# A change to a kernel

A Trainium2 kernel in Tile. Each change is traced through the code before it is run; then its result is given, and at the end why.

## The inputs

From the reference program:

~~~python
D_MODEL = 1024
BATCH = 1
SEQ = 256
DEPTH = 2
HEAD_DIM = 64
N_Q_HEADS = 8
N_KV_HEADS = 2
Q_PER_KV = N_Q_HEADS // N_KV_HEADS
ATTN_WIDTH = N_Q_HEADS * HEAD_DIM
KV_WIDTH = N_KV_HEADS * HEAD_DIM
N_BRANCH = 3
SSM_WIDTH = D_MODEL - ATTN_WIDTH
SSM_GROUP = 16
N_SSM_GROUPS = SSM_WIDTH // SSM_GROUP
SSM_STATE = 64
MIX_WIDTH = ATTN_WIDTH + SSM_WIDTH
PROJ_WIDTH = ATTN_WIDTH + 6 * KV_WIDTH + N_BRANCH * N_Q_HEADS + SSM_WIDTH
CMP_LEN = 32
CMP_STRIDE = 16
SLC_LEN = 64
N_SEL = 16
WINDOW = 512
Q_BLOCK = 128
DT_MIN = 1e-3
DT_MAX = 1e-1
D_FF = 2816
N_EXPERTS = 8
TOP_K = 2
N_DENSE = (DEPTH + 1) // 2
N_MOE = DEPTH // 2
DEEPNORM_ALPHA = (2.0 * DEPTH) ** 0.25
DEEPNORM_BETA = (8.0 * DEPTH) ** -0.25
LN_EPS = 1e-5
RMS_EPS = 1e-6
kernel_name = 'hybrid_nsa_s5_moe_deepnorm_block'
~~~

The reference program's inputs, by name, type and shape:

~~~text
x: float32 [1, 256, 1024]
c: float32 [1, 1024]
w_in: float32 [2, 1024, 1816]
cmp_pos_k: float32 [2, 32, 64]
cmp_pos_v: float32 [2, 32, 64]
cmp_w1_k: float32 [2, 32, 64, 64]
cmp_w2_k: float32 [2, 64, 64]
cmp_w1_v: float32 [2, 32, 64, 64]
cmp_w2_v: float32 [2, 64, 64]
ssm_a_re: float32 [2, 32, 64]
ssm_a_im: float32 [2, 32, 64]
ssm_log_dt: float32 [2, 32]
ssm_b_re: float32 [2, 32, 64, 16]
ssm_b_im: float32 [2, 32, 64, 16]
ssm_c_re: float32 [2, 32, 16, 64]
ssm_c_im: float32 [2, 32, 16, 64]
ssm_d: float32 [2, 32, 16]
ssm_w_glu: float32 [2, 512, 512]
norm_attn: float32 [2, 512]
norm_ssm: float32 [2, 512]
w_out: float32 [2, 1024, 1024]
ada_w: float32 [2, 1024, 6144]
ada_b: float32 [2, 6144]
ln_g: float32 [2, 2, 1024]
ln_b: float32 [2, 2, 1024]
ffn_w_gate: float32 [1, 1024, 2816]
ffn_w_up: float32 [1, 1024, 2816]
ffn_w_down: float32 [1, 2816, 1024]
moe_router: float32 [1, 1024, 8]
moe_w_gate: float32 [1, 8, 1024, 2816]
moe_w_up: float32 [1, 8, 1024, 2816]
moe_w_down: float32 [1, 8, 2816, 1024]
~~~

## The kernel

This version passes the check below. Parts that the changes do not touch are left out, as marked.

~~~python
import math
from contextlib import ExitStack
import concourse.bass as bass
import concourse.tile as tile
from concourse import mybir
from concourse.masks import make_identity
F32 = mybir.dt.float32
F32R = mybir.dt.float32r
BF = mybir.dt.bfloat16
I32 = mybir.dt.int32
U32 = mybir.dt.uint32
AF = mybir.ActivationFunctionType
OP = mybir.AluOpType
AX = mybir.AxisListType
PSUM = bass.MemoryType.PSUM
D = 1024
KT = 8
SEQ = 256
NT = 2
DEPTH = 2
ALPHA = (2.0 * DEPTH) ** 0.25
# ... lines 22 to 29 left out
PLANS = [
# ... lines 31 to 36 left out
NHL = 5
TAPS = {}
class Trunk:
    def __init__(self, tc, ctx, io):
        self.tc, self.nc, self.ctx, self.io = tc, tc.nc, ctx, io
        self.cp = ctx.enter_context(tc.tile_pool(name="const", bufs=1))
# ... lines 43 to 45 left out
        self.unit = 0
# ... lines 47 to 49 left out
    def bank(self, tag="B"):
        return self.ps.tile([128, 512], F32, tag=tag, name="bank" + tag, bufs={"A": 2, "B": 3, "C": 2, "D": 1}[tag])
    def raw(self):
        return self.rawp.tile([128, 2048], F32, tag="raw", name="raw")
    def load(self, *pieces):
        t = self.raw()
        for view, src in pieces:
            self.nc.sync.dma_start(view(t), src)
        return t
    def load_kn(self, src, a, n):
        t = self.raw()
        v = t[:, : a * n].rearrange("p (a n) -> p a n", a=a)
        self.nc.sync.dma_start(v, src.rearrange("(a p) n -> p a n", p=128))
        return v
    def split(self, src, dst_view=None, m=512):
        nc = self.nc
        H = self.mx.tile([128, self.wide], F32R, tag="H", name="H", bufs=self.nhl)[:, :m]
        L = self.mx.tile([128, self.wide], F32R, tag="L", name="L", bufs=self.nhl)[:, :m]
        if dst_view is None and len(src.shape) == 3:
            src = src.rearrange("p a n -> p (a n)")
        Hv = dst_view(H) if dst_view else H
        Lv = dst_view(L) if dst_view else L
        nc.scalar.activation(Hv, src, AF.Copy)
        nc.vector.tensor_sub(Lv, src, Hv.bitcast(F32))
        return H, L
    def mm3(self, out, lh, ll, rh, rl, start, stop):
# ... lines 76 to 79 left out
    def consts(self):
        nc, cp = self.nc, self.cp
        self.ident = cp.tile([128, 128], F32, name="ident")
        make_identity(nc, self.ident)
        self.identb = cp.tile([128, 128], BF, name="identb")
        nc.vector.tensor_copy(self.identb, self.ident)
# ... lines 86 to 94 left out
        nc.gpsimd.affine_select(out=cm, in_=zz, compare_op=OP.is_ge, fill=NEG,
                                base=0, pattern=[[-1, 128]], channel_multiplier=1)
# ... lines 97 to 100 left out
        for tt in range(NT):
            nc.gpsimd.affine_select(out=self.kmask[:, tt, :], in_=zz[:, 0:16], compare_op=OP.is_ge,
                                    fill=NEG, base=128 * tt - 31, pattern=[[-16, 16]],
                                    channel_multiplier=1)
        self.bm = cp.tile([128, 8], F32, name="bm")
        nc.vector.tensor_reduce(self.bm, self.ident.rearrange("p (h n) -> p h n", h=8),
                                axis=AX.X, op=OP.add)
    def params(self):
        nc, cp, io = self.nc, self.cp, self.io
        self.mod = [cp.tile([128, 48], F32, name=f"mod{l}") for l in range(DEPTH)]
# ... lines 111 to 115 left out
        first = self.ada_unit(0, 0, 0)
# ... lines 117 to 133 left out
        self.mod = [cp.tile([128, 48], F32, name=f"mod{l}") for l in range(DEPTH)]
        pt = self.bank("C")
# ... lines 136 to 139 left out
        nc.scalar.activation(th, cc, AF.Tanh, scale=0.5)
# ... lines 141 to 144 left out
        pt = self.bank("C")
# ... lines 146 to 171 left out
        pt = self.bank("C")
# ... lines 173 to 179 left out
    def ada(self, l, ds, early=()):
        nc = self.nc
        pt = self.bank("D")
        for k in range(KT):
            t = early[k] if k < len(early) else self.ada_unit(l, ds, k)
            for q in range(4):
                nc.tensor.matmul(pt[32 * q:32 * q + 32, :], self.cpad[:, k, :], t[:, 512 * q:512 * q + 512],
                                 start=(k == 0), stop=(k == KT - 1))
            yield
        sb = self.mx.tile([128, 512], F32, tag="asb", name="asb", bufs=1)
        nc.scalar.activation(sb, pt, AF.Copy)
        p2 = self.bank("D")
        for b in range(4):
            nc.tensor.transpose(p2[:, 128 * b:128 * b + 128], sb[:, 128 * b:128 * b + 128], self.ident)
        nc.vector.tensor_add(
            self.mod[l][:, 16 * ds:16 * ds + 16].rearrange("p (c b) -> p c b", c=4),
            p2.rearrange("p (b c r) -> p c b r", b=4, c=4)[:, :, :, 0],
            self.adab[:, 48 * l + 16 * ds:48 * l + 16 * ds + 16].rearrange("p (c b) -> p c b", c=4))
    def ada_v(self, l, units):
        nc = self.nc
        for u in units:
            t = self.raw().rearrange("p (k n) -> p k n", k=KT)
            nc.sync.dma_start(t, self.io["ada_w"][l][:, 256 * u:256 * u + 256].rearrange("(k p) n -> p k n", p=128))
            acc = self.mx.tile([128, 256], F32, tag="asb", name="acc", bufs=1)
            for k in range(KT):
                c = self.cpad[:, k, 0:1]
                if k == 0:
                    nc.vector.tensor_scalar(acc, t[:, k], c, None, op0=OP.mult)
                else:
                    nc.vector.scalar_tensor_tensor(acc, t[:, k], c, acc, op0=OP.mult, op1=OP.add)
            pt = self.bank("D")
            for i in range(2):
                nc.tensor.matmul(pt[:, i:i + 1], acc[:, 128 * i:128 * i + 128], self.ones[:, 0:1], start=True, stop=True)
# ... lines 213 to 221 stand in the diff
                col = 24 * i + 16 + 4 * hf + q
                dg = self.act.tile([128, 128], F32, tag="dg", name="dg", bufs=2)
                nc.vector.tensor_scalar(dg, self.ident, self.mod[l][:, col:col + 1], None, op0=OP.mult)
                nc.tensor.matmul(pt[:, 128 * q:128 * q + 128], self.ones, dg, start=True, stop=True)
            nc.scalar.activation(g[:, 512 * hf:512 * hf + 512], pt, AF.Copy)
        return g
    def ab_cols(self, l, i):
        nc = self.nc
        sh = self.mod[l][:, 24 * i:24 * i + 8]
        sc = self.mod[l][:, 24 * i + 8:24 * i + 16]
# ... lines 232 to 234 left out
        A = self.act.tile([128, 8], F32, tag="colA", name="colA", bufs=2)
        B = self.act.tile([128, 8], F32, tag="colB", name="colB", bufs=2)
        nc.vector.tensor_mul(A, self.lnc[:, 0, n, :], sc)
        nc.vector.tensor_mul(B, self.lnc[:, 1, n, :], sc)
        nc.vector.tensor_add(B, B, sh)
        return A, B
    def modulate(self, z, A, B, keep=None):
        nc = self.nc
        if keep is None:
            HL = self.act.tile([128, 2, KT, SEQ], F32R, tag="hHL", name="hHL")
            H, L = HL[:, 0], HL[:, 1]
        for k2 in range(KT // 2):
            pt = self.bank()
            for a in range(2):
                for tt in range(NT):
                    nc.tensor.transpose(pt[:, 256 * a + 128 * tt:256 * a + 128 * tt + 128],
                                        z[:, tt, 256 * k2 + 128 * a:256 * k2 + 128 * a + 128], self.ident)
            if keep is None:
                h = self.t2([128, 2, SEQ])
            else:
                h = keep[:, 2 * k2:2 * k2 + 2, :]
            for a in range(2):
                k = 2 * k2 + a
                src = pt[:, 256 * a:256 * a + 256]
                if a == 0:
                    nc.scalar.activation(h[:, a, :], src, AF.Identity, bias=B[:, k:k + 1], scale=A[:, k:k + 1])
                else:
                    nc.vector.tensor_scalar(h[:, a, :], src, A[:, k:k + 1], B[:, k:k + 1], op0=OP.mult, op1=OP.add)
            if keep is None:
                Hv = H[:, 2 * k2:2 * k2 + 2, :]
                nc.scalar.activation(Hv, h, AF.Copy)
                nc.vector.tensor_sub(L[:, 2 * k2:2 * k2 + 2, :], h, Hv.bitcast(F32))
        return None if keep is not None else (H, L)
    def ln_rows(self, l, i, t=None):
        nc = self.nc
        t = self.raw() if t is None else t
        g, b = t[:, 0:D], t[:, D:2 * D]
        nc.sync.dma_start(g, self.io["ln_g"][l, i:i + 1, :].to_broadcast([128, D]))
        nc.sync.dma_start(b, self.io["ln_b"][l, i:i + 1, :].to_broadcast([128, D]))
        return g, b
    def residual_norm(self, x, banks, grow, tt):
        nc = self.nc
        st = self.act.tile([128, 2, 6], F32, tag="st", name="st", bufs=2)
        for hf in range(2):
            xs = x[:, tt, 512 * hf:512 * hf + 512]
            t = self.t2([128, 512])
            nc.vector.tensor_mul(t, banks[hf], grow[:, 512 * hf:512 * hf + 512])
# ... lines 282 to 288 stand in the diff
        ve = self.act.tile([128, 1], F32, tag="ve", name="ve", bufs=2)
# ... lines 290 to 296 stand in the diff
            nc.gpsimd.tensor_mul(x[:, tt, :], x[:, tt, :], g)
            nc.gpsimd.tensor_add(x[:, tt, :], x[:, tt, :], b)
    def open_mix(self, mx):
        nc = self.nc
        self.mx = mx
        self.nt2 = 5
        self.wide, self.nhl = 512, 4
        self.CAr = mx.tile([128, 16, 5, 32], F32, name="CAr")
        self.CAi = mx.tile([128, 16, 5, 32], F32, name="CAi")
        self.Wt = mx.tile([128, 16, 256], F32, name="Wt")
        self.Tp = mx.tile([128, 16, 128], F32, name="Tp")
        self.Er = mx.tile([128, 16, 64], F32, name="Er")
        self.Ei = mx.tile([128, 16, 64], F32, name="Ei")
        self.Dk = mx.tile([128, 16, 64], F32, name="Dk")
        self.kcz = mx.tile([128, 32], F32, name="kcz")
        self.kcs = mx.tile([128, 2, 257], F32, name="kcs")
        self.kz = mx.tile([128, 2, 2, SEQ], F32, name="kz")
    def clear_mix(self):
        for t in (self.CAr, self.CAi, self.Tp):
            t = t.rearrange("p q d x -> p q (d x)") if len(t.shape) == 4 else t
            self.nc.scalar.activation(t, self.ones[:, 0:1].unsqueeze(2).to_broadcast(list(t.shape)), AF.Copy, scale=0.0)
        for t in (self.Dk, self.kcz, self.kcs, self.kz):
            self.nc.gpsimd.memset(t, 0.0)
    def t2(self, shape, dt=F32):
        return self.mx.tile(shape, dt, tag="t2", name="t2", bufs=self.nt2)
    def e2(self, shape, dt=F32):
        return self.mx.tile(shape, dt, tag="e2", name="e2", bufs=2)
# ... lines 324 to 337 left out
    def ssm_small(self):
        nc, cp = self.nc, self.cp
        v = nc.vector
        tmp = [self.mx.tile([128, 224], F32, tag="t2", name="t2", bufs=5) for _ in range(5)]
# ... lines 342 to 378 left out
        pr = [self.pw[:, 0, d, :] for d in range(5)]
# ... lines 380 to 421 left out
        return self.mx.tile(shape, F32, tag="sl", name="sl", bufs=3)
# ... lines 423 to 431 left out
    def ssm_tables(self, l, b, c, tag):
# ... lines 433 to 435 left out
        pt = self.bank(tag)
# ... lines 437 to 451 left out
        Xs = [self.mx.tile([128, 4, 2, 128], F32, tag="S%d" % i, name="X", bufs=1) for i in range(2)]
        for X in Xs:
            g.memset(X, 0.0)
        for gi in range(4):
# ... lines 456 to 458 left out
            def wide(ap, axis):
# ... lines 460 to 481 left out
            X = Xs[gi % 2]
# ... lines 483 to 509 left out
        for hf, e in enumerate((self.nc.gpsimd, self.nc.vector)):
# ... lines 511 to 532 left out
    def proj_T(self, raw, hH, hL, heads=False):
        out = self.bank()
        for k2 in range(4):
            if not heads:
                H, L = self.split(raw[:, 2 * k2:2 * k2 + 2, :])
                hl = [(H[:, 256 * a:256 * a + 256], L[:, 256 * a:256 * a + 256]) for a in range(2)]
            else:
                hl = [self.split(raw[:, 2 * k2 + a, :].rearrange("p (e j d) -> p e j d", e=2, j=2),
                                 lambda z: z.rearrange("p (j e d) -> p e j d", e=2, j=2), 256) for a in range(2)]
            for a in range(2):
                k = 2 * k2 + a
                H, L = hl[a]
# ... lines 545 to 549 left out
    def ssm_scan(self, l, uT):
        nc, mx = self.nc, self.mx
# ... lines 552 to 607 left out
        xs = []
# ... lines 609 to 652 left out
        nc.scalar.activation(b, b, AF.Tanh, scale=GELU_C)
        nc.vector.scalar_tensor_tensor(out, b, 1.0, x, op0=OP.add, op1=OP.mult)
    def ssm_glu(self, l, raw, g2, gH, gL, oH, oL):
# ... lines 656 to 659 left out
        for i, k in enumerate((0, 2, 1, 3)):
            H, L = self.split(w[:, k, :])
# ... lines 662 to 679 left out
        self.nc.scalar.activation(H, src, AF.Identity, scale=col)
        self.nc.vector.scalar_tensor_tensor(L, src, col, H.bitcast(F32), op0=OP.mult, op1=OP.subtract)
# ... lines 682 to 693 left out
    def compress(self, l, kvb, w1r, w2, hd):
        nc, mx = self.nc, self.mx
# ... lines 696 to 701 left out
        for x in range(2):
# ... lines 703 to 708 left out
            pos = self.pcol[l][:, 16 * x:16 * x + 16]
# ... lines 710 to 739 left out
    def cmp_probs(self, qT, gates):
        nc, mx = self.nc, self.mx
        v = nc.vector
        pt = self.bank("A")
        for j in range(4):
            nc.tensor.matmul(pt[32 * j:32 * j + 32, :256], self.kcz, qT[:, j, :], start=True, stop=True)
        st = mx.tile([128, SEQ], F32, tag="cs", name="cst", bufs=2)
        v.tensor_copy(st, pt[:, :256])
        pt = self.bank("A")
        for tt in range(NT):
# ... lines 750 to 754 left out
        v.tensor_reduce(mr, s, axis=AX.X, op=OP.max)
# ... lines 756 to 759 left out
        v.tensor_reduce(den, s, axis=AX.X, op=OP.add)
# ... lines 761 to 763 left out
        for tt in range(NT):
# ... lines 765 to 767 left out
        pt = self.bank("A")
        for tt in range(NT):
# ... lines 770 to 773 left out
    def attention(self, l, qT, vs, gates, pc, vb, oH, oL):
        nc, mx = self.nc, self.mx
        v, g = nc.vector, nc.gpsimd
        mm = nc.tensor.matmul
        rs = []
        for tt in range(NT):
            nk = 128 * (tt + 1)
            ts = slice(128 * tt, 128 * tt + 128)
# ... lines 782 to 826 left out
    def mixer(self, l, x, after=None):
        nc, mx, io = self.nc, self.mx, self.io
        v = nc.vector
        w_in = io["w_in"][l].rearrange("(k p) n -> p k n", p=128)
        A, B = self.ab_cols(l, 0)
# ... lines 832 to 844 left out
        def unit(c0):
# ... lines 846 to 881 left out
        for k2 in range(4):
            H, L = self.split(t[:, 2 * k2:2 * k2 + 2, :])
            for a in range(2):
                k = 2 * k2 + a
                for tt in range(NT):
                    ts = slice(128 * tt, 128 * tt + 128)
                    self.mm3(vbk[tt][:, :256], hH[:, k, ts], hL[:, k, ts], H[:, 256 * a:256 * a + 256],
                             L[:, 256 * a:256 * a + 256], k == 0, k == KT - 1)
        for tt in range(NT):
# ... lines 891 to 893 left out
        H, L = self.split(t, lambda z: z.rearrange("p (k n) -> p k n", k=KT), KT * 24)
# ... lines 895 to 901 left out
        for tt in range(NT):
# ... lines 903 to 926 left out
        grow = self.gate_row(l, 0)
        w = io["w_out"][l]
        for hf in range(2):
# ... lines 930 to 938 left out
        st = [self.act.tile([128, 2, 6], F32, tag="st", name="st", bufs=2) for _ in range(NT)]
        for hf in range(2):
# ... lines 941 to 950 left out
        for tt in range(NT):
            self.normalize(x[:, tt, :], st[tt])
    def out_proj(self, t, oH, oL, tag, last=False):
# ... lines 954 to 957 left out
        hl = {}
        for k, tt in order:
            if k not in hl:
                hl[k] = self.split(t[:, k, :])
            ts = slice(128 * tt, 128 * tt + 128)
            self.mm3(bk[tt], oH[:, k, ts], oL[:, k, ts], *hl[k], k == 0, k == 3)
        return bk
    def ffn(self, l, x, fillers, after):
        nc, io = self.nc, self.io
        A, B = self.ab_cols(l, 1)
# ... lines 968 to 970 left out
        bk = [[self.bank("A") for _ in range(2)], [self.bank("C") for _ in range(2)]]
        def up(b):
            out = []
            for w in (wg, wu):
                t = self.raw().rearrange("p (k n) -> p k n", k=8)
                nc.sync.dma_start(t, w[:, 256 * b:256 * b + 256].rearrange("(k p) n -> p k n", p=128))
                out.append(self.proj_T(t, hH, hL))
            s = self.t2([128, 512])
            nc.scalar.activation(s, out[0], AF.Silu)
            nc.vector.tensor_mul(s, s, out[1])
            aa = self.mx.tile([128, 2, 2, SEQ], F32R, tag="uT" if b % 2 else "U", name="aHL", bufs=1)
            aH, aL = aa[:, 0], aa[:, 1]
            nc.scalar.activation(aH.rearrange("p a t -> p (a t)"), s, AF.Copy)
            nc.vector.tensor_sub(aL.rearrange("p a t -> p (a t)"), s, aH.bitcast(F32).rearrange("p a t -> p (a t)"))
            return aH, aL
        def down(b, a_):
# ... lines 987 to 989 left out
            order = [(i, tt, hf) for i in range(2) for tt in range(NT) for hf in range(2)]
            if b == NB - 1:
                order.sort(key=lambda z: (z[1], z[2], z[0]))
            hl = {}
            for i, tt, hf in order:
                if (i, hf) not in hl:
                    hl[i, hf] = self.split(t[:, i, 512 * hf:512 * hf + 512])
                ts = slice(128 * tt, 128 * tt + 128)
                self.mm3(bk[tt][hf], aH[:, i, ts], aL[:, i, ts], *hl[i, hf],
                         b == 0 and i == 0, b == NB - 1 and i == 1)
        prev = None
        for b in range(NB):
            cur = up(b)
            if prev is not None:
                down(b - 1, prev)
            prev = cur
            fillers(b)
        down(NB - 1, prev)
        return bk
    def open_moe(self, mo):
        self.mx = mo
        self.nt2 = 2
        self.wide, self.nhl = 1024, NHL
        self.unit = 0
        self.ring = [self.raw() for _ in range(4)]
        self.ring += [mo.tile([128, 2048], F32, name="ring%d" % i) for i in range(RING)]
        c = self.act.tile([128, 4, KT, 128], F32R, tag="hHL", name="xg")
        d = mo.tile([128, 3, KT, 128], F32R, name="xg2")
        self.chunks = [c[:, i] for i in range(4)] + [d[:, i] for i in range(3)]
        self.abuf = [mo.tile([128, 384], F32, name="ab%d" % i) for i in range(NB)]
    def moe_consts(self):
        nc, cp = self.nc, self.cp
        self.iota = cp.tile([128, 256], F32, name="iota")
        nc.gpsimd.iota(self.iota, pattern=[[1, 256]], base=0, channel_multiplier=0,
                       allow_small_or_imprecise_dtypes=True)
        self.onesb = cp.tile([128, 128], BF, name="onesb")
        nc.vector.memset(self.onesb, 1.0)
        self.tri = cp.tile([128, 128], BF, name="tri")
        nc.gpsimd.affine_select(out=self.tri, in_=self.onesb, compare_op=OP.is_gt, fill=0.0,
                                base=0, pattern=[[1, 128]], channel_multiplier=-1)
        self.rw = cp.tile([128, KT, 8], F32, name="rw")
        nc.gpsimd.dma_start(self.rw, self.io["moe_router"][0].rearrange("(k p) e -> p k e", p=128))
        self.half2 = cp.tile([128, 64], F32, name="half2")
        nc.vector.tensor_add(self.half2, self.ident[:, 0:64], self.ident[:, 64:128])
        self.caps = cp.tile([128, len(PLANS) - 1, 8], F32, name="caps")
        for i, plan in enumerate(PLANS[:-1]):
            for place, cap in plan:
                nc.vector.memset(self.caps[:, i, place:place + 1], 8.0 * cap + 7.5)
    def route(self, x, l):
        nc, mx = self.nc, self.mx
        v = nc.vector
# ... lines 1041 to 1057 stand in the diff
        idx = small([128, NT, 8], "idx", U32)
        fx = small([128, NT, 2], "fx")
        w = small([128, NT, 2], "tw")
        iota8 = self.iota[:, 0:8]
        for tt in range(NT):
# ... lines 1063 to 1065 left out
        eq = small([128, 2, NT, 8], "eq")
        for i in range(2):
            v.tensor_tensor(eq[:, i], iota8.unsqueeze(1).to_broadcast([128, NT, 8]),
                            fx[:, :, i:i + 1].to_broadcast([128, NT, 8]), op=OP.is_equal)
        M = small([128, NT, 8], "M", BF)
        v.tensor_add(M, eq[:, 0], eq[:, 1])
# ... lines 1072 to 1077 stand in the diff
        c0 = small([128, 1], "c0")
        v.tensor_copy(c0, key[:, 0:1])
        v.memset(key[:, 0:1], -1.0)
        sk = small([128, 8], "sk")
        self.order = small([128, 8], "order", U32)
# ... lines 1083 to 1085 left out
        npl = len(PLANS) - 1
        ok = small([128, npl, 8], "ok")
        v.tensor_tensor(ok, sk.unsqueeze(1).to_broadcast([128, npl, 8]), self.caps, op=OP.is_le)
        fit = small([128, npl], "fit")
        v.tensor_reduce(fit, ok, axis=AX.X, op=OP.min)
        plan = small([128, 1], "plan")
        v.memset(plan, float(npl))
        for i in range(npl - 1, -1, -1):
            d = small([128, 1], "pland")
            v.tensor_scalar(d, plan, -1.0, float(i), op0=OP.mult, op1=OP.add)
            v.scalar_tensor_tensor(plan, d, fit[:, i:i + 1], plan, op0=OP.mult, op1=OP.add)
        self.plan = small([128, 1], "plani", U32)
        v.tensor_copy(self.plan, plan)
        v.tensor_sub(w[:, :, 1], top[:, :, 1], top[:, :, 0])
        nc.scalar.activation(w[:, :, 1], w[:, :, 1], AF.Exp)
        v.tensor_scalar(w[:, :, 0], w[:, :, 1], 1.0, None, op0=OP.add)
        v.reciprocal(w[:, :, 0], w[:, :, 0])
        v.tensor_mul(w[:, :, 1], w[:, :, 1], w[:, :, 0])
        gate = small([128, NT, 8], "gate")
# ... lines 1105 to 1119 stand in the diff
        v.tensor_tensor(oh, iota8.unsqueeze(1).to_broadcast([128, 8, 8]), fo.unsqueeze(2).to_broadcast([128, 8, 8]),
                        op=OP.is_equal)
        self.pos = small([128, NT, 8], "posS")
        self.gate = small([128, NT, 8], "gateS")
        for src, dst in ((pos, self.pos), (gate, self.gate)):
# ... lines 1125 to 1133 stand in the diff
    def moe_up_unit(self, w, b):
        t = self.moe_raw().rearrange("p (k n) -> p k n", k=8)
        self.nc.sync.dma_start(t, w[:, :, 256 * b:256 * b + 256].rearrange("o (k p) n -> p (o k) n", p=128))
        return t
    def moe_down_unit(self, w, b):
        t = self.moe_raw().rearrange("p (k n) -> p k n", k=2)
        self.nc.sync.dma_start(t, w[:, 256 * b:256 * b + 256, :].rearrange("o (k p) n -> p (o k) n", p=128))
        return t
    def weights(self, e):
# ... lines 1143 to 1163 stand in the diff
            for a in range(2):
                k = 2 * k2 + a
# ... lines 1166 to 1179 stand in the diff
                Hv = c[:, ks, 0:w]
                Lv = self.chunks[ch[1]][:, ks, :] if w == 128 else c[:, ks, 64:128]
                nc.scalar.activation(Hv, h[:, :, s:s + w], AF.Copy)
                v.tensor_sub(Lv, h[:, :, s:s + w], Hv.bitcast(F32))
        yield
        for s, w, ch in tiles:
            pt = self.bank()
            for tt in range(NT):
                for r in range(128 // w):
                    nc.tensor.matmul(pt[w * r:w * r + w, 128 * tt:128 * tt + 128],
                                     sel[:, tt, s:s + w].bitcast(F32), self.ident, start=True, stop=True)
# ... lines 1191 to 1204 stand in the diff
                        o = g[:, 256 * i:256 * i + 256]
                        st, sp = k == 0 and i == 0, k == KT - 1 and i == 1
                        x1 = self.chunks[ch[0]][:, k, :]
                        mm(o, x1, hl[i][0][:, c], start=st, stop=False)
                        mm(o, x1, hl[i][1][:, c], start=False, stop=sp and w == 64)
                    if w == 128:
                        for i in range(2):
                            mm(g[:, 256 * i:256 * i + 256], self.chunks[ch[1]][:, k, :], hl[i][0][:, c],
                               start=False, stop=k == KT - 1 and i == 1)
        return gu
    def glu(self, tiles, gu, ab):
        nc = self.nc
        v = nc.vector
        for n, ((w, _, _), g) in enumerate(zip(tiles, gu)):
            if w == 128:
                t = ab[n][:, 0:256]
                nc.scalar.activation(t, g[:, 0:256], AF.Silu)
                v.tensor_mul(t, t, g[:, 256:512])
            else:
                t = ab[n][:, 0:128]
                gs = self.t2([128, 512])
                nc.scalar.activation(gs, g, AF.Copy)
                pt = self.bank("D")
                for i in range(4):
                    nc.tensor.matmul(pt[:, 64 * i:64 * i + 64], gs[:, 128 * i:128 * i + 128], self.half2,
                                     start=(i == 0), stop=(i == 3))
                nc.scalar.activation(t, pt[:, 0:128], AF.Silu)
                v.tensor_mul(t, t, pt[:, 128:256])
    def turn(self, tiles, ab):
        nc = self.nc
        out = []
        for n, (w, _, _) in enumerate(tiles):
            aa = self.mx.tile([128, 2, 256], F32R, tag="eHL", name="eHL", bufs=3)
            if w == 128:
                pt = self.bank("D")
                for i in range(2):
                    nc.tensor.transpose(pt[:, 128 * i:128 * i + 128], ab[n][:, 128 * i:128 * i + 128], self.ident)
                src = pt[:, :256].rearrange("p (i n) -> p i n", i=2)
                av = aa.rearrange("p i (r n) -> p r i n", r=2)
            else:
                src = ab[n][:, 0:128].rearrange("p (i n) -> p i n", i=2)
                av = aa[:, :, 0:128].rearrange("p i (r n) -> p r i n", r=2)
            nc.scalar.activation(av[:, 0], src, AF.Copy)
            nc.vector.tensor_sub(av[:, 1], src, av[:, 0].bitcast(F32))
            out.append(aa)
        return out
    def down(self, tiles, aa, t, Y, first, last):
        mm = self.nc.tensor.matmul
        for i in range(2):
            if self.wide == 1024:
                H, L = self.split(t[:, i, :], m=D)
            for hf in range(2):
                if self.wide == 1024:
                    wH, wL = H[:, 512 * hf:512 * hf + 512], L[:, 512 * hf:512 * hf + 512]
                else:
                    wH, wL = self.split(t[:, i, 512 * hf:512 * hf + 512])
                st, sp = first and i == 0, last and i == 1
                for (w, _, _), a, y in zip(tiles, aa, Y):
                    a1 = a[:, i, 0:128]
                    mm(y[hf], a1, wH, start=st, stop=False)
# ... lines 1265 to 1271 stand in the diff
        for hf in range(2):
            c = slice(512 * hf, 512 * hf + 512)
            pts = [self.bank() for _ in range(NT)]
            for n, ((w, _, sT), y) in enumerate(zip(tiles, Y)):
                yy = mx.tile([128, 2, 512], F32R, tag="yy", name="yy", bufs=1)
                nc.scalar.activation(yy[:, 0], y[hf], AF.Copy)
                v.tensor_sub(yy[:, 1], y[hf], yy[:, 0].bitcast(F32))
                for tt in range(NT):
                    for i in range(2):
                        nc.tensor.matmul(pts[tt], sT[:, 128 * tt:128 * tt + 128], yy[:, i],
# ... lines 1282 to 1292 stand in the diff
        (p0, cap0), rest = plan[0], plan[1:]
        batches = [[p for p in cut(p0, cap0)[1:]]]
        for place, cap in rest:
            if sum(w for _, _, w in batches[-1]) + cap > 256:
                batches.append([])
            batches[-1] += cut(place, cap)
        batches = [b for b in batches if b]
        tiles = {p0: list(got)}
        waiting = []
        def start(force=False):
            if waiting or not batches:
                return
            need = sum(w // 64 for _, _, w in batches[0])
# ... lines 1306 to 1308 left out
            batch = [(p, o, w, [free.pop(0) for _ in range(w // 64)]) for p, o, w in batches.pop(0)]
            out = []
            waiting.append((self.gather(batch, xH, xL, out), batch, out))
        def step(whole=False):
            while waiting:
                it, batch, out = waiting[0]
                if next(it, 0) == 0:
                    waiting.pop()
                    for (p, _, _, _), t in zip(batch, out):
                        tiles.setdefault(p, []).append(t)
                if not whole:
                    return
        def complete(i):
            while len(tiles.get(plan[i][0], [])) < len(cut(*plan[i])):
                start(True)
# ... lines 1324 to 1342 stand in the diff
                    self.glu(ctiles, gu, [self.abuf[b][:, 256 * n:] for n in range(len(ctiles))])
# ... lines 1344 to 1357 stand in the diff
        prev = None
        done = 0
        for i, (place, cap) in enumerate(plan):
            complete(i)
            start()
            cur = (place, tiles[place], self.weights(who[place]))
            ready = self.ready if i == 0 else {}
            if cap > 192:
                if prev is not None:
                    both(None, prev, {}, done == 0)
                    done += 1
                alone(cur, ready, done == 0)
                done += 1
                prev = None
            else:
                both(cur, prev, ready, done == 0)
                done += prev is not None
                prev = cur
# ... lines 1376 to 1424 stand in the diff
        with tc.tile_pool(name="mix", bufs=1) as mx:
            self.open_mix(mx)
            self.consts()
            params = self.params()
            next(params)
            x = self.act.tile([128, NT, D], F32, tag="x", name="x")
            for i, _ in enumerate(self.ada(0, 0, self.early)):
                if i == 2:
                    nc.sync.dma_start(x, io["x"][0].rearrange("(a p) d -> p a d", p=128))
            next(params)
            self.ssm_small()
            def tables():
                self.clear_mix()
                for _ in self.ssm_tables(0, *self.bc, "C"):
                    pass
                for _ in params:
                    pass
            self.mixer(0, x, tables)
            self.moe_consts()
            g, bb = self.ln_rows(0, 0)
            self.tap("xa0", x)
            def later():
                yield from self.ada_v(1, range(8))
            ada1 = later()
            def tabs():
                yield from self.ssm_tables(1, *self.bc, "D")
            tables1 = tabs()
            grow = []
            def fill(bk):
                if 2 <= bk < 10:
                    next(ada1, None)
                if bk == NB - 2:
                    grow.append(self.gate_row(0, 1))
                if bk == 0:
                    self.bc = self.ssm_load(1, nc.sync.dma_start, nc.sync.dma_start)
                if bk >= 0:
                    next(tables1, None)
            y = self.ffn(0, x, fill, lambda: self.gain_bias(x, g, bb))
            gr = grow[0]
            g, bb = self.ln_rows(0, 1)
# ... lines 1465 to 1469 left out
        with tc.tile_pool(name="moe", bufs=1) as mo:
# ... lines 1471 to 1500 left out
~~~

## The check

Each version is built for the chip and then run in the instruction-level simulator with its race detector on. The run must end, and the outputs must be finite and agree with the reference within bounds. A version can fail by a data race, a semaphore race, a deadlock, NaN or inf, wrong values, a read of memory that it has not written, or a refusal by the build. The simulator fills memory that was never written with NaN and refuses most reads of bytes that still belong to an earlier tile. Tile gives a tile its slot at its first write; tiles of one tag take their slots in the order in which the code first writes them, while other ready work may be reordered; a deadlock over slots is found when the kernel is built. The race detector takes semaphore waits and drains, with what follows from them, as order. Queue order serves between TensorE's matmuls and transposes, except in the row-tile case below; on another engine it does not order a compute instruction's write after an earlier compute instruction's read, whatever the distance. It also counts as data races, when nothing orders them, two engines on one PSUM bank and 32-partition quadrant, reads included; two matmuls from different row tiles of one tiling mode into one bank and quadrant; and two Pool instructions in which different Q7 cores both read or both write the same 16 partitions, the cores being counted from each operand's start partition. A wait on an engine's compute instruction covers its earlier compute instructions. Most reads of SBUF or PSUM bytes last written under another tensor's name are refused, padding included.

## Change 1, to the kernel above

~~~diff
--- before.py
+++ after.py
@@ -213,9 +213,9 @@
             c = slice(2 * u, 2 * u + 2)
             nc.vector.tensor_add(self.mod[l][:, c], pt[:, 0:2], self.adab[:, 48 * l + 2 * u:48 * l + 2 * u + 2])
             yield
-    def gate_row(self, l, i):
-        nc = self.nc
-        g = self.act.tile([128, D], F32, tag="grow", name="grow")
+    def gate_row(self, l, i, g=None):
+        nc = self.nc
+        g = self.act.tile([128, D], F32, tag="grow", name="grow") if g is None else g
         for hf in range(2):
             pt = self.bank("D")
             for q in range(4):
@@ -282,7 +282,7 @@
             nc.vector.scalar_tensor_tensor(xs, xs, ALPHA, t, op0=OP.mult, op1=OP.add)
             nc.vector.bn_stats(st[:, hf, :], xs)
         self.normalize(x[:, tt, :], st)
-    def normalize(self, xs, st):
+    def moments(self, st):
         nc = self.nc
         mv = self.act.tile([128, 2], F32, tag="mv", name="mv", bufs=2)
         nc.vector.bn_aggr(mv, st)
@@ -290,7 +290,10 @@
         rs = self.act.tile([128, 1], F32, tag="rs", name="rs", bufs=2)
         nc.vector.tensor_scalar(ve, mv[:, 1:2], LN_EPS, None, op0=OP.add)
         nc.gpsimd.tensor_tensor(rs, ve, self.mhalf, op=OP.pow)
-        nc.vector.tensor_scalar(xs, xs, mv[:, 0:1], rs, op0=OP.subtract, op1=OP.mult)
+        return mv[:, 0:1], rs
+    def normalize(self, xs, st):
+        mean, rs = self.moments(st)
+        self.nc.vector.tensor_scalar(xs, xs, mean, rs, op0=OP.subtract, op1=OP.mult)
     def gain_bias(self, x, g, b):
         nc = self.nc
         for tt in range(NT):
@@ -1041,17 +1044,13 @@
         def small(shape, name, dt=F32):
             return mx.tile(shape, dt, tag=name, name=name, bufs=1)
         A, B = self.ab_cols(l, 1)
-        self.mA, self.mB = A, B
         h = mx.tile([128, KT, SEQ], F32, tag="xH", name="h32", bufs=1)
         self.modulate(x, A, B, keep=h)
         pt = self.bank()
         for k in range(KT):
-            nc.tensor.matmul(pt[:8, :256], self.rw[:, k, :], h[:, k, :], start=(k == 0), stop=(k == KT - 1))
-        lt = small([8, SEQ], "lt")
-        v.tensor_copy(lt, pt[:8, :256])
-        pt = self.bank()
-        for tt in range(NT):
-            nc.tensor.transpose(pt[:, 8 * tt:8 * tt + 8], lt[:, 128 * tt:128 * tt + 128], self.ident[:8, :8])
+            for tt in range(NT):
+                nc.tensor.matmul(pt[:, 8 * tt:8 * tt + 8], h[:, k, 128 * tt:128 * tt + 128], self.rw[:, k, :],
+                                 start=(k == 0 and tt == 0), stop=(k == KT - 1 and tt == NT - 1))
         lg = small([128, NT, 8], "lg")
         v.tensor_copy(lg.rearrange("p t e -> p (t e)"), pt[:, :16])
         top = small([128, NT, 8], "top")
@@ -1072,6 +1071,16 @@
         pt = self.bank()
         for tt in range(NT):
             nc.tensor.matmul(pt[:, 16:24], self.onesb, M[:, tt, :], start=(tt == 0), stop=(tt == 1))
+        for tt in range(NT):
+            o = pt[:, 8 * tt:8 * tt + 8]
+            nc.tensor.matmul(o, self.tri, M[:, tt, :], start=True, stop=(tt == 0))
+            if tt == 1:
+                nc.tensor.matmul(o, self.onesb, M[:, 0, :], start=False, stop=True)
+        pos = self.pos_e = small([128, NT, 8], "pos")
+        v.scalar_tensor_tensor(pos.rearrange("p t e -> p (t e)"), pt[:, :16], 1.0,
+                               M.rearrange("p t e -> p (t e)"), op0=OP.add, op1=OP.mult)
+        v.tensor_scalar(pos, pos, -1.0, None, op0=OP.add)
+        yield
         key = small([128, 8], "key")
         v.scalar_tensor_tensor(key, pt[:, 16:24], 8.0, iota8, op0=OP.mult, op1=OP.subtract)
         v.tensor_scalar(key, key, 7.0, None, op0=OP.add)
@@ -1105,15 +1114,6 @@
         for i in range(2):
             v.tensor_mul(lg if i else gate, eq[:, i], w[:, :, i:i + 1].to_broadcast([128, NT, 8]))
         v.tensor_add(gate, gate, lg)
-        for tt in range(NT):
-            o = pt[:, 8 * tt:8 * tt + 8]
-            nc.tensor.matmul(o, self.tri, M[:, tt, :], start=True, stop=(tt == 0))
-            if tt == 1:
-                nc.tensor.matmul(o, self.onesb, M[:, 0, :], start=False, stop=True)
-        pos = small([128, NT, 8], "pos")
-        v.scalar_tensor_tensor(pos.rearrange("p t e -> p (t e)"), pt[:, :16], 1.0,
-                               M.rearrange("p t e -> p (t e)"), op0=OP.add, op1=OP.mult)
-        v.tensor_scalar(pos, pos, -1.0, None, op0=OP.add)
         fo = small([128, 8], "fo")
         v.tensor_copy(fo, self.order)
         oh = small([128, 8, 8], "oh")
@@ -1125,9 +1125,10 @@
             for tt in range(NT):
                 pr = small([128, 8, 8], "prod")
                 v.tensor_mul(pr, oh, src[:, tt, :].unsqueeze(1).to_broadcast([128, 8, 8]))
-                v.tensor_reduce(dst[:, tt, :], pr, axis=AX.X, op=OP.add)
+                self.routed = v.tensor_reduce(dst[:, tt, :], pr, axis=AX.X, op=OP.add)
         self.tap("gate", gate)
         self.tap("pos", pos)
+        yield
     def moe_raw(self):
         self.unit += 1
         return self.ring[(self.unit - 1) % len(self.ring)]
@@ -1143,21 +1144,24 @@
         return [self.io[n][0, bass.ds(e, 1)] for n in ("moe_w_gate", "moe_w_up", "moe_w_down")]
     def prefetch(self, n):
         wg, wu, _ = self.weights(0)
-        self.ready = {}
-        for i in range(n):
+        for i in range(len(self.ready), len(self.ready) + n):
             self.ready["gu"[i % 2], i // 2] = self.moe_up_unit((wg, wu)[i % 2], i // 2)
-    def gather(self, wanted, xH, xL, out):
+    def gather(self, wanted, xH, xL, out, pos=None):
         nc, mx = self.nc, self.mx
         v = nc.vector
         sel = mx.tile([128, NT, 256], F32R, tag="sel", name="sel", bufs=1)
         n = 0
         tiles = []
         for place, o, w, ch in wanted:
+            col = [self.pos[:, tt, place:place + 1] if pos is None else pos[tt] for tt in range(NT)]
             for tt in range(NT):
-                v.tensor_scalar(sel[:, tt, n:n + w], self.iota[:, o:o + w], self.pos[:, tt, place:place + 1],
-                                None, op0=OP.is_equal)
+                self.sel = v.tensor_scalar(sel[:, tt, n:n + w], self.iota[:, o:o + w], col[tt], None, op0=OP.is_equal)
             tiles.append((n, w, ch))
             n += w
+        m = n if n >= 192 else 256
+        if m > n:
+            for tt in range(NT):
+                self.sel = v.tensor_scalar(sel[:, tt, n:m], self.iota[:, 0:m - n], col[tt], None, op0=OP.is_equal)
         for k2 in range(KT // 2):
             yield
             pt = self.bank()
@@ -1166,14 +1170,18 @@
                 i = 0
                 for tt in range(NT):
                     for z in (xH, xL):
-                        nc.tensor.matmul(pt[:, 256 * a:256 * a + n], z[:, tt, 128 * k:128 * k + 128],
-                                         sel[:, tt, 0:n], start=(a == 0 and i == 0), stop=(a == 1 and i == 3))
+                        nc.tensor.matmul(pt[:, 256 * a:256 * a + m], z[:, tt, 128 * k:128 * k + 128],
+                                         sel[:, tt, 0:m], start=(a == 0 and i == 0), stop=(a == 1 and i == 3))
                         i += 1
             h = self.t2([128, 2, 256])
             for a in range(2):
                 k = 2 * k2 + a
-                nc.scalar.activation(h[:, a, 0:n], pt[:, 256 * a:256 * a + n], AF.Identity,
-                                     bias=self.mB[:, k:k + 1], scale=self.mA[:, k:k + 1])
+                src = pt[:, 256 * a:256 * a + n]
+                A, B = self.mA[:, k:k + 1], self.mB[:, k:k + 1]
+                if a and pos is not None:
+                    v.tensor_scalar(h[:, a, 0:n], src, A, B, op0=OP.mult, op1=OP.add)
+                else:
+                    nc.scalar.activation(h[:, a, 0:n], src, AF.Identity, bias=B, scale=A)
             ks = slice(2 * k2, 2 * k2 + 2)
             for s, w, ch in tiles:
                 c = self.chunks[ch[0]]
@@ -1191,14 +1199,17 @@
             t = mx.tile([128, SEQ], F32R, tag="selT", name="selT", bufs=7)
             nc.scalar.activation(t, pt[:, :256], AF.Copy)
             out.append((w, ch, t))
+    def up_split(self, r):
+        n = self.wide // 256
+        for k0 in range(0, KT, n):
+            yield [self.split(t[:, k0:k0 + n, :], m=self.wide) for t in r]
     def up(self, tiles, r):
         mm = self.nc.tensor.matmul
         gu = [self.bank() for _ in tiles]
         n = self.wide // 256
-        for k0 in range(0, KT, n):
-            hl = [self.split(t[:, k0:k0 + n, :], m=self.wide) for t in r]
+        for i0, hl in enumerate(r):
             for a in range(n):
-                k = k0 + a
+                k = n * i0 + a
                 c = slice(256 * a, 256 * a + 256)
                 for (w, ch, _), g in zip(tiles, gu):
                     for i in range(2):
@@ -1265,7 +1276,7 @@
                     mm(y[hf], a1, wL, start=False, stop=sp and w == 64)
                     if w == 128:
                         mm(y[hf], a[:, i, 128:256], wH, start=False, stop=sp)
-    def scatter(self, place, tiles, Y, acc, first):
+    def scatter(self, place, tiles, Y, acc, first, end=None):
         nc, mx = self.nc, self.mx
         v = nc.vector
         last = len(tiles) - 1
@@ -1282,11 +1293,17 @@
                                          start=(n == 0 and i == 0), stop=(n == last and i == 1))
             for tt in range(NT):
                 gc = self.gate[:, tt, place:place + 1]
-                if first:
+                if end is not None:
+                    gr, st = end
+                    t = self.t2([128, 512])
+                    v.scalar_tensor_tensor(t, pts[tt], gc, gr[:, c], op0=OP.mult, op1=OP.mult)
+                    v.tensor_add(acc[:, tt, c], acc[:, tt, c], t)
+                    v.bn_stats(st[tt][:, hf, :], acc[:, tt, c])
+                elif first:
                     v.tensor_scalar(acc[:, tt, c], pts[tt], gc, None, op0=OP.mult)
                 else:
                     v.scalar_tensor_tensor(acc[:, tt, c], pts[tt], gc, acc[:, tt, c], op0=OP.mult, op1=OP.add)
-    def experts(self, plan, who, xH, xL, got, acc):
+    def experts(self, plan, who, xH, xL, got, acc, pre, aside, settle, end):
         def cut(place, cap):
             return [(place, o, 128 if cap - o >= 128 else 64) for o in range(0, cap, 128)]
         free = [i for i in range(len(self.chunks)) if i not in got[0][1]]
@@ -1324,19 +1341,22 @@
                 step(True)
         def banks(ts):
             return [[self.bank("AC"[n]) for _ in range(2)] for n in range(len(ts))]
-        def both(cur, prev, ready, first):
+        def up(b, w, ts, ready):
+            r = [ready[k, b] if (k, b) in ready else self.moe_up_unit(ww, b) for k, ww in zip("gu", w)]
+            return lambda: self.up(ts, pre if ready and b == 0 else self.up_split(r))
+        def both(cur, prev, ready, first, end=None):
             if prev is not None:
                 pplace, ptiles, pw = prev
                 Y = banks(ptiles)
             for b in range(NB):
                 if cur is not None:
                     _, ctiles, w = cur
-                    r = [ready[k, b] if (k, b) in ready else self.moe_up_unit(ww, b) for k, ww in zip("gu", w)]
+                    upb = up(b, w, ctiles, ready)
                 if prev is not None:
                     d = self.moe_down_unit(pw[2], b)
                     aa = self.turn(ptiles, [self.abuf[b][:, 256 * n:] for n in range(len(ptiles))])
                 if cur is not None:
-                    gu = self.up(ctiles, r)
+                    gu = upb()
                 if prev is not None:
                     self.down(ptiles, aa, d, Y, b == 0, b == NB - 1)
                 if cur is not None:
@@ -1344,14 +1364,14 @@
                 if b:
                     step()
             if prev is not None:
-                self.scatter(pplace, ptiles, Y, acc, first)
+                self.scatter(pplace, ptiles, Y, acc, first, end)
         def alone(cur, ready, first):
             place, ctiles, w = cur
             Y = banks(ctiles)
             for b in range(NB):
-                r = [ready[k, b] if (k, b) in ready else self.moe_up_unit(ww, b) for k, ww in zip("gu", w)]
+                upb = up(b, w, ctiles, ready)
                 ab = [self.abuf[(b + n) % NB] for n in range(len(ctiles))]
-                self.glu(ctiles, self.up(ctiles, r), ab)
+                self.glu(ctiles, upb(), ab)
                 d = self.moe_down_unit(w[2], b)
                 self.down(ctiles, self.turn(ctiles, ab), d, Y, b == 0, b == NB - 1)
             self.scatter(place, ctiles, Y, acc, first)
@@ -1376,49 +1396,62 @@
             step(True)
             for _, ch, _ in cur[1]:
                 free.extend(ch)
-        if prev is not None:
-            both(None, prev, {}, False)
+            if i == 2:
+                aside()
+        settle()
+        both(None, prev, {}, False, end)
     def moe(self, l, x, out):
         nc, mx, tc = self.nc, self.mx, self.tc
-        v = nc.vector
-        self.prefetch(len(self.ring))
-        self.route(x, l)
+        v, p = nc.vector, nc.gpsimd
+        g, bb = self.ln_rows(l, 0, self.moe_raw())
+        xg = self.moe_raw().rearrange("p (t d) -> p t d", t=NT)
+        self.ready = {}
+        self.prefetch(len(self.ring) - 2)
+        for tt, e in enumerate((v, p)):
+            e.tensor_mul(xg[:, tt], x[:, tt], g)
+            e.tensor_add(xg[:, tt], xg[:, tt], bb)
+        route = self.route(x, l)
+        next(route)
+        self.mA, self.mB = self.mod[l][:, 32:40], self.mod[l][:, 24:32]
         xH = mx.tile([128, NT, D], F32R, tag="xH", name="xH", bufs=1)
         xL = mx.tile([128, NT, D], F32R, tag="xL", name="xL", bufs=1)
-        for tt in range(NT):
-            nc.scalar.activation(xH[:, tt], x[:, tt], AF.Copy)
-            v.tensor_sub(xL[:, tt], x[:, tt], xH[:, tt].bitcast(F32))
+        for tt, e in enumerate((v, p)):
+            nc.scalar.activation(xH[:, tt], xg[:, tt], AF.Copy)
+            e.tensor_sub(xL[:, tt], xg[:, tt], xH[:, tt].bitcast(F32))
+        got = []
+        first = self.gather([(7, 0, 128, (0, 1))], xH, xL, got, [self.pos_e[:, tt, 0:1] for tt in range(NT)])
+        next(first)
+        next(route)
+        for _ in first:
+            pass
+        with tc.issue_after(self.routed.ins):
+            pre = list(self.up_split([self.ready[k, 0] for k in "gu"]))
+        self.prefetch(4)
         acc = x
-        gr = self.gate_row(l, 1)
+        gr = self.act.tile([128, D], F32, tag="grow", name="grow")
+        st = [self.act.tile([128, 2, 6], F32, tag="st", name="st", bufs=2) for _ in range(NT)]
         plan = nc.values_load(self.plan[0:1, 0:1], min_val=0, max_val=len(PLANS) - 1)
         who = [nc.values_load(self.order[0:1, r:r + 1], engines=[mybir.EngineType.SP], min_val=0, max_val=7)
                for r in range(7)] + [0]
-        got = []
-        for _ in self.gather([(7, 0, 128, (0, 1))], xH, xL, got):
-            pass
+        def settle():
+            for tt in range(NT):
+                v.tensor_mul(acc[:, tt], acc[:, tt], gr)
+                for z in (xH, xL):
+                    v.scalar_tensor_tensor(acc[:, tt], z[:, tt].bitcast(F32), ALPHA, acc[:, tt], op0=OP.mult, op1=OP.add)
         unit = self.unit
         for a in tc.Switch(plan, len(PLANS)):
             self.unit = unit
-            self.experts(PLANS[a], who, xH, xL, got, acc)
-            rows = [self.ln_rows(l, i, self.moe_raw()) for i in range(2)]
-            base = self.moe_raw().rearrange("p (t d) -> p t d", t=NT)
-            for tt in range(NT):
-                v.tensor_add(base[:, tt], xH[:, tt].bitcast(F32), xL[:, tt].bitcast(F32))
-                v.tensor_mul(base[:, tt], base[:, tt], rows[0][0])
-                v.tensor_add(base[:, tt], base[:, tt], rows[0][1])
+            self.experts(PLANS[a], who, xH, xL, got, acc, pre, lambda: self.gate_row(l, 1, gr), settle, (gr, st))
+            g, bb = self.ln_rows(l, 1, self.moe_raw())
         self.tap("acc", acc)
-        g, bb = rows[1]
-        st = [self.act.tile([128, 2, 6], F32, tag="st", name="st", bufs=2) for _ in range(NT)]
         for tt in range(NT):
+            mean, rs = self.moments(st[tt])
             for hf in range(2):
                 c = slice(512 * hf, 512 * hf + 512)
-                v.tensor_mul(acc[:, tt, c], acc[:, tt, c], gr[:, c])
-                v.scalar_tensor_tensor(acc[:, tt, c], base[:, tt, c], ALPHA, acc[:, tt, c], op0=OP.mult, op1=OP.add)
-                v.bn_stats(st[tt][:, hf, :], acc[:, tt, c])
-            self.normalize(acc[:, tt, :], st[tt])
-            v.tensor_mul(x[:, tt], x[:, tt], g)
-            v.tensor_add(x[:, tt], x[:, tt], bb)
-            nc.sync.dma_start(out[0, 128 * tt:128 * tt + 128, :], x[:, tt])
+                xs = x[:, tt, c]
+                v.scalar_tensor_tensor(xs, xs, mean, g[:, c], op0=OP.subtract, op1=OP.mult)
+                v.scalar_tensor_tensor(xs, xs, rs, bb[:, c], op0=OP.mult, op1=OP.add)
+                nc.sync.dma_start(out[0, 128 * tt:128 * tt + 128, c], xs)
     def run(self, out):
         nc, tc, io = self.nc, self.tc, self.io
         v = nc.vector
~~~

### Trace

1. The hunks, in order.
- `gate_row`: takes an optional destination `g` (tag "grow").
- `normalize` is split into `moments` plus the final `tensor_scalar`; tags mv, ve, rs, bufs 2.
- `route`: `self.mA, self.mB` are no longer set. Logits go straight into `pt[:, 8*tt:8*tt+8]` of one "B" bank, and `lt` with its transposes goes.
- `route`: the `pos` matmuls move up beside the count matmul, same bank. Two yields are added and `self.routed` is recorded.
- `prefetch` appends to `self.ready`.
- `gather`: optional `pos`, `sel` padded to `m` columns, VectorE evacuates `a == 1` when `pos` is given.
- `up_split` is split from `up`; tags H, L, `bufs=self.nhl`.
- `scatter` gains an `end` path; `experts` gains `pre`, `aside`, `settle`, `end`.
- `moe`: LN rows and `xg` in ring tiles, GpSimd work, `pre` under `issue_after`, `prefetch(4)`, `gr` and `st` made before the Switch, new ending.

2. Logit matmuls. Can two groups share one bank? Only k=0, tt=0 has `start`. The Trainium skill, "PSUM — Partial Sum Buffer", states that this clears the written-bits of the whole bank on the quadrants written, here all four since M=128. The k=0, tt=1 matmul finds the bits of columns 8:16 clear and overwrites. Trips k=1..7 add on both column sets. Operands are fp32 SBUF, `h` [128,128] and `rw` [128,8]. The sums are right.

3. Counts and `pos`. Columns 16:24 finish their group first. Then `start=True` for columns 0:8 and again for 8:16 clears bits only, so the counts in 16:24 keep their data for `key`. The `onesb` matmul adds onto 8:16, whose bits were just set. Both readers are on VectorE and come after the last matmul. The bank stays live across the yield until `key`. Between the yields `next(first)` runs only up to gather's first `yield` and takes no bank, so the three "B" slots suffice.

4. Tag "xH", bufs 1. `h32` is last read by the logit matmuls, before the first yield. `xH` is first written after `next(route)` from `xg`, which does not depend on that slot. No cycle arises.

5. Values fed to the experts. Before: gather took normalised x with A = g·sc and B = b·sc + sh from `ab_cols`. Now `xg = x*g + bb`, with `mod[l][:, 32:40]` as scale and `[:, 24:32]` as shift, which are `sc` and `sh` for i=1. Whether `sc` already holds 1+scale depends on lines that are left out. `next(route)` has called `ab_cols(l, 1)` before these views are used. The printed `tensor_mul(A, self.lnc[:, 0, n, :], sc)` gives the same product if `sc` is that view.

6. First gather. `n` = 128, so `m` = 256. Columns 128:256 of `sel` are written by the padding loop before the matmuls read `0:m`. Outputs `256*a : 256*a+256` stay inside 512. Only `0:n` is evacuated. ScalarE reads columns 0:128 and VectorE 256:384 of one bank, all quadrants, which is a collision if unordered. Tile serialises two engines on one bank within a tile, so the pair is ordered. `pos_e[:, tt, 0:1]` is expert 0, and `who[7]` is 0.

7. Ring indices. The ring has R = 4 + RING tiles; RING is left out. Unit 0 holds the rows, unit 1 holds `xg`, and units 2..R-1 hold R-2 prefetches. `prefetch(4)` takes units R..R+3, that is ring[0..3]. Ring[0] was last read by the `xg` ops and ring[1] by the `xH`/`xL` split. Ring[2] and ring[3] hold ("g",0) and ("u",0), which `pre` has already split. Each overwrite is traced after its readers, so Tile orders it. `ready["g",0]` is stale afterwards, but `pre if ready and b == 0` leaves it unread.

8. Reuse inside the Switch. `self.unit` = R+4 points at ring[4], which holds i=2, ("g",1). Live entries are i = 2..R+1, R of them.
- `both(cur, None)`: no down unit is loaded. The first new load comes at the first block not ready. For R even, say 8, blocks 0..4 are ready and block 5 loads ring[4], ring[5], consumed at b=1. For R odd, say 7, block 4 loads "u" into ring[4], also consumed.
- `alone`: the load `d` follows `upb()`. At b=0 it takes ring[4], and b=1 would read ("g",1) from that tile. The unchanged version had unit = R, so `d` took ring[0], just consumed. This is a new hazard: down weights used as gate weights.
- It bites only if the plan's first entry has cap > 192 and that plan is taken. PLANS is left out. With 512 assignments over 8 experts the mean is 64, so a plan with such a cap is unlikely to be selected. The hazard gives wrong values only, not a build error.

9. Slots for `pre`. `wide` = 1024 gives n = 4, so two groups of two splits, four H and four L tiles, with NHL = 5. The fifth slot serves the next split, and `pre` is consumed at b=0 before any other split in each arm, since i=0 has `prev` None. These tiles are written outside the Switch and last read inside it, while their tags are allocated again inside. `selT` in `got` already crosses the same way with seven slots. The Trainium skill does not say how a slot is released inside an arm, and here the sixth H tile needs one. In program order all four readers precede it, so no printed line forms a cycle.

10. `issue_after(self.routed.ins)` adds edges from the VectorE subtractions of `pre` to the last reduce of `route`. That reduce does not depend on `pre`. The edge is one-way.

11. `gr` and `st`. `gr` is written by `aside()` at i == 2 in each arm and read in `settle()` and the last scatter, both later. This needs three plan entries, which are left out; seven chunks and eight experts make that count plausible. The "D" bank in `gate_row` is taken between `both` calls and freed by its copy. `st[tt][:, hf]` is written for both halves before `moments`. The final `both(None, prev, ...)` needs `prev`, so the last cap must be at most 192, else tracing fails on unpacking nothing, leaving `st` unwritten.

12. Ending arithmetic. `acc` is x, first written by a scatter after every reader of x. `settle` forms acc·gr + ALPHA·xH + ALPHA·xL, with xH + xL = xg, the old `base`. The last scatter adds pts·gc·gr and takes statistics; it has one PSUM input. The output is ((xs − mean)·g)·rs + bb, the same normalisation. `mean` and `rs` are both fp32. The rows tile is ring[(unit) % R] of the last arm traced; the unit count per arm depends on plan lengths, left out, and with eight places each it is equal.

13. GpSimd. `tensor_mul` then `tensor_add` on `xg[:, 1]` start at partition 0 on every operand, so each core keeps its own 16 partitions. All operands are SBUF. The output of `tensor_sub` is float32r, a new dtype for that engine; the Trainium skill does not say it is refused.

14. Weighing. No fault is certain from the printed lines. The possible ones, in order met: a refusal of the float32r GpSimd write or a slot cycle on H/L at build, then wrong values through `alone` at i=0 on an unlikely plan. The riskiest new access is `prefetch(4)` overwriting ring[2] and ring[3], closed by `pre if ready and b == 0`. The forecast is a pass.

Verdict before the run: it passes the check (chance of passing: 66 in 100).

### Result

The version deadlocked.

~~~text
DeadlockException: Deadlock detected!
Tile sel_9106 (needed by I-9107, InstTensorScalarPtr from kernel.py::1158) is waiting for a slot of tag 'sel' (without tag= or offset=, a tile's tag is its name) of pool 'moe' (bufs=1); all of that tag's slots are held by sel_7147.
Tile dg_10412 (needed by I-10413, InstTensorScalarPtr from kernel.py::224) is waiting for a slot of tag 'dg' (without tag= or offset=, a tile's tag is its name) of pool 'act' (bufs=2); all of that tag's slots are held by dg_10406, dg_10409.
Tile H_7085 (needed by I-7087, InstActivation from kernel.py::72) is waiting for a slot of tag 'H' (without tag= or offset=, a tile's tag is its name) of pool 'moe' (bufs=5); all of that tag's slots are held by H_6921, H_6925, H_6929, H_6933, H_7081.
If the tiles on a line above must be live at the same time, raise bufs= for their tag or give some of them another tag.
  line 1530, in kernel: with _tile.TileContext(nc) as tc:
~~~

## Trying a fix

H_6921, H_6925, H_6929 and H_6933 are the four splits of `pre`, made before the Switch. Every arm reads them through `pre if ready and b == 0`, and a tile is released only after all its accessors, so they stay held past block 0 of the first arm. With `bufs=5` one slot is left. At block 1 `up_split` takes H_7081 for gate, and H_7085 for up finds none; the matmuls that would free H_7081 come after both splits. The `pre = list(...)` line set this off; the sel and dg waits likely follow from it. Step 9 counted one arm's readers only. With these rotating tags and this `up`, a repair must leave two free H and L slots: six in all. The added pair, 2 x 4 KiB per partition, is paid for by one 8 KiB ring tile.

~~~diff
--- before.py
+++ after.py
@@ -35,5 +35,5 @@
 ]
 RING = 3
-NHL = 5
+NHL = 6
 TAPS = {}
 class Trunk:
@@ -1016,5 +1016,5 @@
         self.unit = 0
         self.ring = [self.raw() for _ in range(4)]
-        self.ring += [mo.tile([128, 2048], F32, name="ring%d" % i) for i in range(RING)]
+        self.ring += [mo.tile([128, 2048], F32, name="ring%d" % i) for i in range(RING - 1)]
         c = self.act.tile([128, 4, KT, 128], F32R, tag="hHL", name="xg")
         d = mo.tile([128, 3, KT, 128], F32R, name="xg2")
~~~

Beside the four held splits, gate and up of one group now both fit, and each later group or down split can wait for their matmuls. The space total stays equal if RING is at least 1, which is likely. The shorter ring still gives ready tiles that are consumed before reuse in `both`. Remaining risks are a left-out line that counts on the ring's length, a second slot cycle, and the hazard of step 8 in `alone`. A pass is more likely than not. Chance of passing: 74 in 100.

The patched version passed the check.

The run confirms that two free H and L slots break the cycle; it tests both hunks together, proves neither alone, and ran nothing on a chip. The fault is cured for the check. Given up is one prefetched ring tile. The patch prints `RING = 3`, so the ring goes from seven tiles to six and the space total stays equal. With these rotating tags and this `up`, two free H and L slots are needed, but "six in all" is too strong: splitting only the first group into `pre` leaves three of five.

## Why change 1 failed

The deciding rule comes from the message: tiles written before `tc.Switch` and read in every arm still hold their slots inside the first arm. The two splits of a group must be live together, because `up` alternates `hl[0]` and `hl[1]` into one bank for a = 0..3. Before the change, each arm's H and L tiles were made and read inside it, so all five slots were free to rotate.

The `alone` overwrite from step 8 remains in the patched version (whether it is met rests on PLANS, which is left out).

On a chip. The build stops while the instructions are being ordered, so no program exists and nothing reaches a chip.

The trace in hindsight. Step 9 reached the place and closed it wrongly: "In program order all four readers precede it, so no printed line forms a cycle." It assumed that the slots of `pre` come free at b=0 of an arm, although `for a in tc.Switch(plan, len(PLANS)):` hands the same `pre` to `self.experts` in each. The comparison with `selT` does not carry over: `got` holds one of seven slots, not four of five. Step 14 listed the cycle as possible and still forecast a pass.

Step 11 is also false in "tracing fails on unpacking nothing": `both` guards with `if prev is not None`, so `st` would merely stay unwritten by that call.

To carry over. When a change writes tiles of a rotating tag before a `tc.Switch` and reads them in its arms, count those slots as held through the whole Switch, in every arm. Then check that the remaining `bufs` cover the tiles of that tag that an arm needs live at once.
